# A change to a kernel

A Trainium2 kernel in Tile for eight cores. Each change is traced through the code before it is run; then its result is given, and at the end why.

## The inputs

From the reference program:

~~~python
D_MODEL = 1024
BATCH = 1
SEQ = 2048
DEPTH = 1
N_HEADS = 16
HEAD_DIM = D_MODEL // N_HEADS
N_MIXERS = 2
CHUNK = 64
LEFT_CHUNKS = 8
BAND = (LEFT_CHUNKS + 1) * CHUNK
REL_CLIP = 128
N_REL = (CHUNK - 1) + REL_CLIP + 1
Q_BLOCK = 128
D_FF = int(math.ceil(D_MODEL * 8 / 3 / 256) * 256)
N_A_LAYERS = (DEPTH + N_MIXERS - 1) // N_MIXERS
RMS_EPS = 1e-6
kernel_name = "hybrid_chunkattn_stickbreak_trunk"
_drawn_inputs = setup_float32
def setup_float32(seed: int = 0) -> dict:
    key = jax.random.key(0)
    ks = jax.random.split(key, 12)
    d, f = D_MODEL, D_FF
    nrm = lambda k, shape, fan: jax.random.normal(k, shape, jnp.float32) * (fan ** -0.5)
    gain = lambda k: 1.0 + 0.02 * jax.random.normal(k, (DEPTH, d), jnp.float32)
    return {
        "x": jax.random.normal(ks[0], (BATCH, SEQ, d), jnp.float32),
        "g_pre_mix": gain(ks[1]),
        "g_post_mix": gain(ks[2]),
        "w_qkv": nrm(ks[3], (DEPTH, d, 3 * d), d),
        "w_o": nrm(ks[4], (DEPTH, d, d), d),
        "rel_bias": 0.5 * jax.random.normal(ks[5], (N_A_LAYERS, N_HEADS, N_REL), jnp.float32),
        "g_pre_ffn": gain(ks[6]),
        "g_post_ffn": gain(ks[7]),
        "w_gate": nrm(ks[8], (DEPTH, d, f), d),
        "w_up": nrm(ks[9], (DEPTH, d, f), d),
        "w_down": nrm(ks[10], (DEPTH, f, d), f),
    }
def setup_float32(seed=0):
    import zlib
    import numpy as np
    out = dict(_drawn_inputs(seed))
    spreads = {}
    factors = {'g_post_mix': 3.414, 'g_pre_ffn': 3.305, 'g_post_ffn': 4.957}
    for name, (base, spread) in spreads.items():
        noise = np.random.default_rng([zlib.crc32(name.encode()), seed]).standard_normal(out[name].shape)
        drawn = base * np.exp(spread * noise) if base else spread * noise
        out[name] = __import__('jax').numpy.asarray(drawn.astype(out[name].dtype))
    for name, factor in factors.items():
        out[name] = (out[name] * factor).astype(out[name].dtype)
    return out
def setup_inputs():
    return {k: jnp.asarray(v).astype(jnp.bfloat16) for k, v in setup_float32(0).items()}
~~~

## The kernel

This version passes the check below. Parts that the changes do not touch are left out, as marked.

~~~python
import numpy as np
import concourse.bass as bass
import concourse.tile as tile
from concourse import mybir
from concourse.libnrt import (
    PhysicalAddress,
    get_dma_mask_from_physical,
    logical_to_physical_core_id,
)
BF = mybir.dt.bfloat16
F32 = mybir.dt.float32
ACT = mybir.ActivationFunctionType
ALU = mybir.AluOpType
EPS = 1e-6
H = 16
FF = 2816
NF = 22
FORCE = 0
def input_shard_spec():
    return {"x": (None, ("core_a", "core_b", "hbm"), None)}
def _peer(arm, r):
    lg = arm.logical - arm.logical % 8 + r
    me = logical_to_physical_core_id(arm.logical, arm.node_id_4, trn_type="TRN2")
    phys = logical_to_physical_core_id(lg, arm.node_id_4, trn_type="TRN2")
    pa = PhysicalAddress.from_phys(phys)
    return dict(
        pid=pa.pnc,
        routing_id=pa.rid,
        dma_engine_mask=get_dma_mask_from_physical(me, phys),
    )
def _inc(arm, src):
    lg = arm.logical - arm.logical % 8 + src
    me = logical_to_physical_core_id(arm.logical, arm.node_id_4, trn_type="TRN2")
    phys = logical_to_physical_core_id(lg, arm.node_id_4, trn_type="TRN2")
    return bin(get_dma_mask_from_physical(phys, me)).count("1")
def kernel(tc, ins, outs):
# ... lines 37 to 39 left out
    GROUPS = [list(range(8))]
    POOL, SP = mybir.EngineType.Pool, mybir.EngineType.SP
    from contextlib import ExitStack
    es = ExitStack()
    with es:
        sb = es.enter_context(tc.sbuf_pool(name="sb", bufs=1))
        dr = es.enter_context(
            tc.tile_pool(name="dr", bufs=1, space=bass.MemoryType.DRAM)
        )
        ps = es.enter_context(tc.psum_pool(name="ps", bufs=1))
        def T(name, shape, dtype, offset):
            return sb.tile(shape, dtype, name=name, offset=offset)
        WK, WV, WQ, WO, GA, UP, REST = 0, 16384, 32768, 49152, 65536, 110592, 155648
        cur = [REST]
        def R(name, shape, dtype):
            n = int(np.prod(shape[1:])) * (2 if dtype == BF else 4)
            o = cur[0]
            cur[0] += (n + 31) // 32 * 32
            t = T(name, shape, dtype, o)
            return t
        wk = T("wk", [128, 8, 1024], BF, WK)
        wv = T("wv", [128, 8, 1024], BF, WV)
        wq = T("wq", [128, 8, 1024], BF, WQ)
        wo = T("wo", [128, 8, 1024], BF, WO)
        x_sb = R("x_sb", [128, 2, 1024], BF)
        act0_off = cur[0]
        cur[0] += 5632
        hT = T("hT", [128, 8, 256], BF, act0_off)
        x2 = [x_sb[:, i, :] for i in range(2)]
        gpm = R("gpm", [128, 1024], BF)
        qbd_off = cur[0]
        qbd = R("qbd", [128, 2, 8, 2, 128], BF)
        kt_own = R("kt_own", [128, 8, 256], BF)
# ... lines 73 to 76 left out
        eb = R("eb", [128, H, 2, 128], BF)
        ident = R("ident", [128, 128], BF)
        anti = R("anti", [128, 128], BF)
        gT = R("gT", [128, 16], F32)
# ... lines 81 to 86 left out
        def after(inst, *others):
            for o in others:
                tc.add_manual_dep(
                    inst.ins, o.ins.name,
                    mybir.DependencyInfo(mybir.DependencyClass.Sync, mybir.DependencyReason.DATA),
                    reason="bound the loads in flight",
                )
        def in_order(inst, other):
            tc.add_manual_dep(
                inst.ins, other.ins.name,
                mybir.DependencyInfo(mybir.DependencyClass.NoSync, mybir.DependencyReason.DATA),
                reason="issue the loads in this order",
            )
        stream = []
        def load(dst, src, ahead=4, behind=None):
            d = nc.sync.dma_start(out=dst, in_=src)
            if stream:
                in_order(d, stream[-1])
            if behind is None and len(stream) >= ahead:
                behind = stream[-ahead]
            if behind is not None:
                after(d, behind)
            stream.append(d)
            return d
        rb = T("rb", [H, 192], BF, GA)
        ext = T("ext", [H, 384], BF, GA + 512)
        nb = T("nb", [H, 1], F32, GA + 2048)
        graw = T("graw", [16, 128], BF, GA + 4096)
        x_v = x_d[0].rearrange("(t p) c -> p t c", p=128)
        wqkv_v = wqkv_d[0].rearrange("(k p) c -> p k c", p=128)
        nc.sync.dma_start(out=x_sb[:, 0, :], in_=x_v[:, 0, :])
        nc.scalar.dma_start(out=x_sb[:, 1, :], in_=x_v[:, 1, :])
        nc.sync.dma_start(
            out=graw[0:8, :], in_=ins["g_pre_mix"][0].rearrange("(a b) -> a b", b=128)
        )
        nc.scalar.dma_start(
            out=graw[8:16, :], in_=ins["g_pre_ffn"][0].rearrange("(a b) -> a b", b=128)
        )
        for k0 in range(0, 8, 2):
            load(wk[:, k0 : k0 + 2, :], wqkv_v[:, k0 : k0 + 2, 1024:2048], 99)
        nc.gpsimd.dma_start(out=rb[:], in_=ins["rel_bias"][0])
        warm = T("warm", [128, 128], BF, UP + 4096)
        nc.vector.memset(warm[:], 0.0)
        nc.vector.memset(mhalf, -0.5)
        nc.vector.memset(kt_halo[:], 0.0)
        nc.gpsimd.memset(ext[:], 1.0)
        wps = ps.tile([128, 128], F32, name="wps", tag="acc", bufs=2)
        for _ in range(23):
            nc.tensor.matmul(wps[:], lhsT=warm[:], rhs=warm[:], start=True, stop=True)
        nc.gpsimd.memset(anti[:], 0.0)
        nc.gpsimd.affine_select(
            out=anti[:], in_=anti[:], compare_op=ALU.not_equal, fill=1.0, base=-127,
            pattern=[[1, 128]], channel_multiplier=1,
        )
        nc.gpsimd.memset(ident[:], 0.0)
        nc.gpsimd.affine_select(
            out=ident[:], in_=ident[:], compare_op=ALU.not_equal, fill=1.0, base=0,
            pattern=[[-1, 128]], channel_multiplier=1,
        )
        nc.gpsimd.memset(v_halo[:, 1], 0.0)
        nstat = [0]
        rstd_last = []
        def st_col():
            c = nstat[0]
            nstat[0] += 1
            return stat[:, c : c + 1]
        def rstd_of(last, first=None):
            r, e = st_col(), st_col()
            if first is None:
                nc.gpsimd.tensor_scalar(e, last, EPS, None, ALU.add)
            else:
                f = st_col()
                nc.gpsimd.tensor_scalar(f, first, EPS, None, ALU.add)
                nc.gpsimd.tensor_tensor(e, last, f, ALU.add)
            rstd_last[:] = [nc.gpsimd.tensor_tensor(r, e, mhalf, ALU.pow)]
            return r
        sq = [T(f"sq{t}", [128, 1024], BF, UP + 2048 * t) for t in range(2)]
        dg = [T(f"dg{t}", [128, 128], F32, UP + 4608 + 512 * t) for t in range(2)]
        ones = T("ones", [128, 128], F32, UP + 5632)
        nc.vector.memset(ones[:], 1.0)
        ms = [st_col(), st_col()]
        nc.scalar.activation(sq[0][:], x_sb[:, 0, :], ACT.Square, scale=1.0 / 32, accum_out=ms[0])
        tps = {}
        for t in range(2):
            tt = ps.tile([128, 2, 4, 128], F32, name="tp", tag="st", bufs=2)
            for k0 in (0, 4):
                tps[t, k0] = tp = tt[:, k0 // 4]
                for k in range(4):
                    nc.tensor.matmul(
                        tp[:, k, :], lhsT=x_sb[:, t, (k0 + k) * 128 : (k0 + k + 1) * 128],
                        rhs=anti[:], start=True, stop=True,
                    )
            if t == 0:
                gps = ps.tile([128, 512], F32, name="gps", tag="o", bufs=2)
                nc.tensor.matmul(gps[:, 0:16], lhsT=graw[:], rhs=ident[0:16, 0:16], start=True, stop=True)
                nc.vector.tensor_copy(gT[:], gps[:, 0:16])
        for k in (0, 2):
            for t in range(2):
                dve_h = nc.vector.tensor_tensor(
                    hT[:, k : k + 2, t * 128 : (t + 1) * 128], tps[t, 0][:, k : k + 2],
                    gT[:, k : k + 2].unsqueeze(2).to_broadcast([128, 2, 128]), ALU.mult,
                )
        for t in range(2):
            for k in range(4):
                act_h = nc.scalar.activation(
                    hT[:, 4 + k, t * 128 : (t + 1) * 128], tps[t, 4][:, k], ACT.Copy,
                    scale=gT[:, 4 + k : 5 + k],
                )
        sq_1 = nc.vector.scalar_tensor_tensor(
            sq[1][:], x_sb[:, 1, :], 1.0 / 1024, x_sb[:, 1, :], ALU.mult, ALU.mult, accum_out=ms[1]
        )
        after(sq_1, dve_h)
# ... lines 199 to 203 left out
        ext_d = dr.tile([H, 384], BF, name="ext_d")
# ... lines 205 to 207 left out
        junk = T("junk", [H, 192], F32, GA + 9216)
        def count(v, lo, hi, c):
            o = junk if v.shape[0] == H else junkl
            nc.vector.scalar_tensor_tensor(o[:], v, lo, v, ALU.max, ALU.is_equal, accum_out=cnt[0 : v.shape[0], c : c + 1])
            nc.vector.scalar_tensor_tensor(o[:], v, hi, v, ALU.min, ALU.is_equal, accum_out=cnt[0 : v.shape[0], c + 1 : c + 2])
        one = st_col()
        nc.gpsimd.memset(one, 1.0)
        for k0 in range(0, 8, 2):
# ... lines 216 to 226 left out
        kacc = [ps.tile([128, 2, 256], F32, name="kacc", tag="acc", bufs=2)[:] for j in range(2)]
        kacc2 = ps.tile([128, 2, 2, 256], F32, name="kacc", tag="st", bufs=2)
        kacc += [kacc2[:, 0], kacc2[:, 1]]
        for k0 in range(0, 8, 2):
# ... lines 231 to 236 left out
        rps = ps.tile([128, 512], F32, name="rps", tag="o", bufs=2)
# ... lines 238 to 250 left out
        va = ps.tile([128, 2, 512], F32, name="va", tag="st", bufs=2)
        for n in range(2):
            vacc[0, n] = va[:, n]
            vacc[1, n] = ps.tile([128, 512], F32, name="va", tag="acc", bufs=2)[:]
        for k0 in range(0, 8, 2):
# ... lines 256 to 272 left out
        pieces = []
# ... lines 274 to 277 left out
        ) as cc:
            for arm in tc.SwitchCoreId([POOL], n=256):
                rank = arm.logical % 8
                if rank == 7:
                    cc.wait_entry_barrier(synchronizes=[kt_halo[:], v_halo[:]])
                for i, (own, _, slot) in enumerate(pieces):
                    for d in (1, 2):
# ... lines 285 to 288 left out
                for i, (_, _, slot) in enumerate(pieces):
                    inc = sum(_inc(arm, rank - d) for d in (1, 2) if rank - d >= 0)
                    if inc:
                        cc.wait_inc(
                            cc.sems[i], inc, acquire=[slot(0), slot(1)], expected_ns=(5000, 7000)[i]
                        )
        PB = [
# ... lines 296 to 298 left out
        OT = T("OT", [128, 8, 128], BF, WK + 12288)
# ... lines 300 to 304 left out
        def q_proj(m):
            qa = ps.tile([128, 512], F32, name="qa", tag="acc", bufs=2)
            for k in range(8):
                nc.tensor.matmul(
                    qa[:, 0:256], lhsT=wq[:, k, m * 128 : (m + 1) * 128], rhs=hT[:, k, :],
                    start=(k == 0), stop=(k == 7),
                )
            qv = qa[:, 0:256].rearrange("p (t q) -> p t q", q=128)[:, :, ::-1]
            rv = rbc[:].rearrange("p (t q) -> p t q", q=128)[:, :, ::-1]
            last = nc.vector.scalar_tensor_tensor(qbd[:, :, m, 0, :], qv, 0.125, rv, ALU.mult, ALU.mult)
            return last
        def kt_tile(i, m):
            if i < 4:
                return kt_halo[:, i // 2, m, (i % 2) * 128 : (i % 2 + 1) * 128]
            return kt_own[:, m, (i - 4) * 128 : (i - 3) * 128]
        def v_tile(i, h):
            if i < 4:
                return v_halo[:, i // 2, i % 2, h, :]
            return v_own[:, i - 4, h, :]
        npb = [0]
        pbuf = {}
        def scores(qt, m):
            pair = PB[npb[0] // 2 % 5]
            npb[0] += 1
            P = pbuf[qt, m] = pair[:, m % 2]
            half = [slice(0, 64), slice(64, 128)]
            s = ps.tile([128, 2, 4, 128], F32, name="s", tag="st", bufs=2)
# ... lines 332 to 342 left out
            s = ps.tile([128, 2, 4, 128], F32, name="s", tag="st", bufs=2)
# ... lines 344 to 353 left out
        def bias(qt, m, *behind):
            P = pbuf[qt, m]
            ebv = eb[:, 2 * m : 2 * m + 2, ::-1, :].rearrange("p h t q -> p t h q")
            after(nc.vector.tensor_tensor(P[:, 3:5], P[:, 3:5], ebv, ALU.mult), *behind)
        ops = {}
        on_done = {}
        def pv(qt, m):
            P = pbuf[qt, m]
            if m % 2 == 0:
                ops[qt] = ps.tile([128, 4, 65], F32, name="o", tag="acc" if qt and m >= 4 else "o", bufs=2)
# ... lines 364 to 378 left out
        def out_steps(qt, On, OT, mg, tag="acc", behind=None):
            for half in range(2):
                tp = ps.tile([128, 4, 128], BF, name="tpo", tag=tag, bufs=2)
# ... lines 382 to 387 left out
            for n in range(2):
                ma = ps.tile([128, 512], F32, name="ma", tag="acc", bufs=2)
# ... lines 390 to 417 left out
            nc.vector.tensor_scalar(h2[:], x2[qt], r2, None, ALU.mult)
        def out_proj(*args):
            for _ in out_steps(*args):
                pass
        def ffn_in(qt, tag="acc"):
            for half in range(2):
                tp2 = ps.tile([128, 4, 128], BF, name="tp2", tag=tag, bufs=2)
                for k in range(4):
                    nc.tensor.transpose(tp2[:, k, :], h2[:, (4 * half + k) * 128 : (4 * half + k + 1) * 128], ident[:])
                nc.vector.tensor_tensor(
                    h2T[qt][:, 4 * half : 4 * half + 4], tp2[:],
                    gT[:, 8 + 4 * half : 12 + 4 * half].unsqueeze(2).to_broadcast([128, 4, 128]), ALU.mult,
                )
        nth = [0]
        def ffn_up(rt, j):
            if j % 2:
                a = ps.tile([128, 2, 2, 128], F32, name="gu", tag="acc", bufs=2)
            else:
                a = ps.tile([128, 2, 2, 2, 128], F32, name="gu", tag="st", bufs=2)[:, 0]
            for gi, w in enumerate((wg, wu)):
                for c in range(2):
                    f = 2 * j + c
                    for k in range(8):
                        nc.tensor.matmul(
                            a[:, gi, c, :], lhsT=w[:, k, f * 128 : (f + 1) * 128], rhs=h2T[rt][:, k, :],
                            start=(k == 0), stop=(k == 7),
                        )
            t = th[nth[0] % 2]
            nth[0] += 1
            nc.scalar.activation(t[:], a[:, 0], ACT.Tanh, scale=0.5)
            nc.vector.scalar_tensor_tensor(t[:], t[:], 1.0, a[:, 0], ALU.add, ALU.mult)
            nc.vector.scalar_tensor_tensor(
                act[rt][:, 2 * j : 2 * j + 2, :], t[:], 0.5, a[:, 1], ALU.mult, ALU.mult
            )
        def with_true_max():
            for t in range(2):
                nc.sync.dma_start(out=x_sb[:, t, :], in_=x_v[:, t, :])
            a0 = act[0][:].rearrange("p a b -> p (a b)")
            a1 = act[1][:].rearrange("p a b -> p (a b)")
            fon = [a0[:, 0:1024], a0[:, 1024:2048]]
            P = a0[:, 2048:2688]
            PT = a1[:, 2048:2688].rearrange("p (t q) -> p t q", q=128)
            tab = a1[:, 0:2048].rearrange("p (h t k) -> p h t k", h=8, t=2)
            frb, fext = a0[0:H, 2048:2240], a0[0:H, 2240:2624]
            rbd = ins["rel_bias"][0]
            nc.sync.dma_start(out=frb, in_=rbd)
            nc.sync.dma_start(
                out=b191[:], in_=bass.AP(rbd.tensor, rbd.offset + 191, [[0, 128], [192, H]]),
                allow_slow_non_contiguous=True,
            )
            nc.vector.tensor_copy(fext[:, 64:256], frb)
            nc.vector.tensor_copy(fext[:, 0:64], frb[:, 0:1].to_broadcast([H, 64]))
            nc.vector.tensor_copy(fext[:, 256:384], frb[:, 191:192].to_broadcast([H, 128]))
            fext_d = dr.tile([H, 384], BF, name="fext_d")
            nc.sync.dma_start(out=fext_d[:], in_=fext)
            fd = fext_d[:]
            far = stat[:, nstat[0] : nstat[0] + H]
            nstat[0] += H
            nc.vector.tensor_copy(far, b191[:])
            absent = []
            for slot in range(2):
                c = st_col()
                nc.vector.tensor_scalar(c, v_halo[:, slot, 0, 0, 64:65], -1.0, 3e38, ALU.add, ALU.mult)
                absent.append(c)
            here = st_col()
            nc.vector.memset(here, 0.0)
            ma, mb = st_col(), st_col()
            for g in range(2):
                nc.sync.dma_start(
                    out=tab, in_=bass.AP(fd.tensor, fd.offset + 384 * 8 * g, [[1, 128], [384, 8], [1, 256]])
                )
                for qt in range(2):
                    for hh in range(8):
                        h = 8 * g + hh
                        m, a = h // 2, h % 2
                        sab = ps.tile([128, 2, 4, 128], F32, name="sab", tag="st", bufs=2)
                        sa, sc = sab[:, 0], sab[:, 1]
                        for t in range(5):
                            s_t = sa[:, t] if t < 4 else sc[:, 0]
                            nc.tensor.matmul(
                                s_t, lhsT=qbd[64 * a : 64 * a + 64, qt, m, 0, :],
                                rhs=kt_tile(qt + t, m)[64 * a : 64 * a + 64], start=True, stop=True
                            )
                        for t in range(5):
                            s_t = sa[:, t] if t < 4 else sc[:, 0]
                            mk = absent[(qt + t) // 2] if qt + t < 4 else here
                            if t < 3:
                                nc.vector.tensor_scalar(s_t, s_t, far[:, h : h + 1], mk, ALU.add, ALU.add)
                            else:
                                nc.vector.scalar_tensor_tensor(s_t, s_t, mk, tab[:, hh, 4 - t], ALU.add, ALU.add)
                        nc.vector.memset(sa[64:128, 0, 64:128], -3e38)
                        nc.vector.memset(sc[0:64, 0, 0:64], -3e38)
                        nc.vector.tensor_reduce(ma, sa.rearrange("p t k -> p (t k)"), mybir.AxisListType.X, ALU.max)
                        nc.vector.tensor_reduce(mb, sc[:, 0], mybir.AxisListType.X, ALU.max)
                        nc.vector.tensor_scalar(ma, ma, mb, -1.0, ALU.max, ALU.mult)
                        nc.scalar.activation(P[:, 0:512], sa.rearrange("p t k -> p (t k)"), ACT.Exp, bias=ma)
                        nc.scalar.activation(P[:, 512:640], sc[:, 0], ACT.Exp, bias=ma)
                        pt = ps.tile([128, 8, 128], BF, name="pt", tag="acc", bufs=2)
                        for t in range(5):
                            nc.tensor.transpose(pt[:, t], P[:, t * 128 : (t + 1) * 128], ident[:])
                        nc.vector.tensor_copy(PT, pt[:, 0:5])
                        o = ps.tile([128, 4, 65], F32, name="fo", tag="acc", bufs=2)
                        for t in range(5):
                            nc.tensor.matmul(
                                o[:, 0], lhsT=PT[:, t], rhs=v_tile(qt + t, h), start=(t == 0), stop=(t == 4)
                            )
                        lv = linv[qt][:, h : h + 1]
                        nc.vector.reciprocal(lv, o[:, 0, 64:65])
                        nc.vector.tensor_scalar(fon[qt][:, h * 64 : h * 64 + 64], o[:, 0, 0:64], lv, None, ALU.mult)
            for qt in range(2):
                out_proj(
                    qt, fon[qt], a1[:, 0:1024].rearrange("p (k q) -> p k q", q=128), a1[:, 1024:2048]
                )
                ffn_in(qt)
            for qt in range(2):
                for j in range(NF // 2):
                    ffn_up(qt, j)
        def wdt(f):
            return (wd_k[:, f] if f < 8 else wd_v[:, f - 8] if f < 16 else wd_q[:, f - 16])
        order = list(range(16, NF)) + list(range(8, 16)) + list(range(8))
        def down_mms(rt, n, ya):
            for i, f in enumerate(order):
                nc.tensor.matmul(
                    ya[:], lhsT=act[rt][:, f, :], rhs=wdt(f)[:, n * 512 : (n + 1) * 512],
                    start=(i == 0), stop=(i == NF - 1),
                )
        def ffn_down(rt, ya_done=None):
            parts = []
            for n in range(2):
                sl = slice(n * 512, (n + 1) * 512)
                if n == 0 and ya_done is not None:
                    ya = ya_done
                else:
                    ya = ps.tile([128, 512], F32, name="ya", tag="acc", bufs=2)
                    down_mms(rt, n, ya)
                c = st_col()
                nc.scalar.activation(junk3[:, sl], ya[:], ACT.Square, scale=1.0 / 32, accum_out=c)
                nc.vector.tensor_tensor(yg[:, sl], ya[:], gpf[:, sl], ALU.mult)
                parts.append(c)
            r = rstd_of(parts[1], parts[0])
            for n in range(2):
                sl = slice(n * 512, (n + 1) * 512)
                nc.vector.scalar_tensor_tensor(oo0[:, sl], yg[:, sl], r, x2[rt][:, sl], ALU.mult, ALU.add)
        ARMS = [POOL, SP]
        def gather_first(cc):
            out_v = out[0].rearrange("(r t p) c -> p r t c", t=2, p=128)
            for arm in tc.SwitchCoreId(ARMS, n=256):
                rank = arm.logical % 8
                if rank:
                    cc.remote_dma(recv0[:, rank], oo0[:], remote_sem=cc.sems[rank % 2], **_peer(arm, 0))
                else:
                    cc.wait_entry_barrier(synchronizes=[recv0[:, 1:]] + [g[:] for g in recv1])
                    nc.sync.dma_start(out=out_v[:, 0, 0], in_=oo0[:])
                    for first in (2, 1):
                        cc.wait_inc(
                            cc.sems[first % 2], sum(_inc(arm, s) for s in range(first, 8, 2)),
                            acquire=[recv0[:, first::2]],
                        )
                        for s in range(first, 8, 2):
                            nc.sync.dma_start(out=out_v[:, s, 0], in_=recv0[:, s])
        def down_pieces(cc):
            for w in (2, 4):
                step = 128 // w
                nc.vector.tensor_tensor(
                    pair[w][:].rearrange("p (a b) -> p a b", a=w),
                    ident[:, 0:step].unsqueeze(1).to_broadcast([128, w, step]),
                    ident[:, step : 2 * step].unsqueeze(1).to_broadcast([128, w, step]), ALU.add,
                )
                for i in range(2, w):
                    nc.vector.tensor_tensor(
                        pair[w][:].rearrange("p (a b) -> p a b", a=w), pair[w][:].rearrange("p (a b) -> p a b", a=w),
                        ident[:, i * step : (i + 1) * step].unsqueeze(1).to_broadcast([128, w, step]), ALU.add,
                    )
            rps2 = ps.tile([128, 512], F32, name="rps2", tag="o", bufs=2)
            def finish(i, w, ya):
                nw = 1024 // w
                c, e, r = (late[:, 3 * i + j : 3 * i + j + 1] for j in range(3))
                nc.tensor.matmul(rps2[:, i : i + 1], lhsT=pair[w][:], rhs=c, start=True, stop=True)
                nc.scalar.activation(e, rps2[:, i : i + 1], ACT.Sqrt, bias=eps[:], scale=1.0)
                nc.vector.tensor_tensor(yg[:, 0:nw], ya[:, 0:nw], gpfc[w][:], ALU.mult)
                nc.vector.reciprocal(r, e)
                nc.vector.scalar_tensor_tensor(oo1[i][:], yg[:, 0:nw], r, x2c[i][:], ALU.mult, ALU.add)
                gather_piece(cc, i, pieces1[i][0], w)
            before = None
            for i, (q0, w) in enumerate(pieces1):
                nr, nw = 128 // w, 1024 // w
                ya = ps.tile([128, 512], F32, name="ya", tag="acc", bufs=2)
                for j, f in enumerate(order):
                    if j == 6 and before:
                        finish(*before)
                    for n in range(w):
                        nc.tensor.matmul(
                            ya[nr * n : nr * n + nr, 0:nw], lhsT=act[1][:, f, q0 : q0 + nr],
                            rhs=wdt(f)[:, n * nw : (n + 1) * nw], start=(j == 0), stop=(j == NF - 1),
                            tile_position=(0, nr * n),
                        )
                nc.scalar.activation(
                    junk3[:, 0:nw], ya[:, 0:nw], ACT.Square, scale=1.0 / 32, accum_out=late[:, 3 * i : 3 * i + 1]
                )
                before = (i, w, ya)
            finish(*before)
        def gather_piece(cc, i, q0, w):
            nr, nw = 128 // w, 1024 // w
            rows = out[0].rearrange("(s q) c -> s q c", s=8)[:, 128 + q0 : 128 + q0 + nr, :]
            got = recv1[i]
            even_odd = cc.sems[2 * i + 2 : 2 * i + 4]
            for arm in tc.SwitchCoreId(ARMS, n=256):
                rank = arm.logical % 8
                if rank and w == 2:
                    cc.remote_dma(got[:, rank], oo1[i][:], remote_sem=even_odd[rank % 2], **_peer(arm, 0))
                elif rank:
                    b, g = rank // 2, rank % 2
                    for n in range(w):
                        cc.remote_dma(
                            got[nr * b : nr * b + nr, g, n * nw : (n + 1) * nw], oo1[i][nr * n : nr * n + nr],
                            remote_sem=even_odd[rank % 2], **_peer(arm, 0),
                        )
                else:
                    nc.sync.dma_start(out=rows[0].rearrange("q (n c) -> n q c", n=w), in_=oo1[i][:])
                    for first in (2, 1):
                        block = got[:, first::2] if w == 2 else got[nr * (first // 2) : 128, first % 2]
                        cc.wait_inc(
                            even_odd[first % 2],
                            sum(_inc(arm, s) for s in range(first, 8, 2)) * (1 if w == 2 else w),
                            acquire=[block],
                        )
                        if w == 2:
                            for n in range(w):
                                nc.sync.dma_start(
                                    out=rows[first::2, :, n * nw : (n + 1) * nw].rearrange("s q c -> q s c"),
                                    in_=block[nr * n : nr * n + nr],
                                )
                        else:
                            nc.sync.dma_start(out=rows[first::2], in_=block)
        q_proj(0)
        q_proj(1)
        scores(0, 0)
        q_last = q_proj(2)
        wo_v = wo_d[0].rearrange("(k p) c -> p k c", p=128)
        for k0 in (0, 4):
            after(load(wo[:, k0 : k0 + 4], wo_v[:, k0 : k0 + 4], 99), q_last)
        load(gpm[:], ins["g_post_mix"][0].partition_broadcast(128), 99)
        g_v = ins["w_gate"][0].rearrange("(k p) c -> p k c", p=128)
        u_v = ins["w_up"][0].rearrange("(k p) c -> p k c", p=128)
        for c0 in range(0, FF, 352):
            load(wg[:, :, c0 : c0 + 352], g_v[:, :, c0 : c0 + 352])
            load(wu[:, :, c0 : c0 + 352], u_v[:, :, c0 : c0 + 352])
        for m in range(1, 6):
            scores(0, m)
# ... lines 667 to 669 left out
        for m in range(8):
            bias(0, m, q_last)
            nc.gpsimd.memset(pbuf[0, m][0:64, 4, :, 0:64], 0.0)
        h2 = T("h2", [128, 1024], BF, WQ + 12288)
        h2T = [T("h2T0", [128, 8, 128], BF, WQ + 14336), None]
        act = [T("act0", [128, NF, 128], BF, act0_off), None]
        d_v = ins["w_down"][0].rearrange("(f p) c -> p f c", p=128)
        wd_q = T("wd_q", [128, 6, 1024], BF, WQ)
        for f in range(0, 6, 2):
            load(wd_q[:, f : f + 2], d_v[:, 16 + f : 18 + f])
        steps = out_steps(0, On[:], OT[:], mg[:], behind=(1, 3))
        for m in range(4):
# ... lines 682 to 691 left out
        for _ in range(3):
# ... lines 693 to 700 left out
        for _ in steps:
            pass
        for _ in range(1 + 6):
            next(steps1)
        ffn_in(0, "o")
        for _ in steps1:
# ... lines 707 to 713 left out
        for f in range(0, 8, 2):
            load(wd_v[:, f : f + 2], d_v[:, 8 + f : 10 + f])
        wd_k = T("wd_k", [128, 8, 1024], BF, WK)
        for f in range(0, 8, 2):
            load(wd_k[:, f : f + 2], d_v[:, f : f + 2])
        act[1] = T("act1", [128, NF, 128], BF, eb_off)
        ffn_up(0, 9)
        ffn_up(0, 10)
        count(linv[0][:], 1e-25, 1e10, 0)
        count(linv[1][:], 1e-25, 1e10, 2)
        fps = ps.tile([128, 512], F32, name="fps", tag="o", bufs=2)
        nc.tensor.matmul(fps[0:1, 0:6], lhsT=one, rhs=cnt[:], start=True, stop=True)
        tot = st_col()
        nc.vector.tensor_reduce(tot[0:1], fps[0:1, 0:6], mybir.AxisListType.X, ALU.add)
        nc.vector.tensor_scalar(flag[:], tot[0:1], float(4 * 128 * H + 2 * 192 * H + FORCE), None, ALU.not_equal)
        for j in range(NF // 2):
            ffn_up(1, j)
        ya_first = ps.tile([128, 512], F32, name="ya_first", tag="o", bufs=2)
        down_mms(0, 0, ya_first)
        unsafe = nc.values_load(flag[0:1, 0:1], min_val=0, max_val=1)
        with tc.If(unsafe == 1, preferred_fallthrough_block=True):
            with_true_max()
            down_mms(0, 0, ya_first)
        recv0 = T("recv0", [128, 8, 1024], BF, WO)
        gpf = T("gpf", [128, 1024], BF, qbd_off + 5632)
        load(gpf[:], ins["g_post_ffn"][0].partition_broadcast(128), 99)
        oo0 = T("oo0", [128, 1024], BF, qbd_off + 7680)
        yg = T("yg", [128, 1024], BF, qbd_off + 11776)
        junk3 = T("junk3", [128, 1024], BF, qbd_off + 13824)
        pieces1 = ((0, 2), (64, 4), (96, 4))
        recv1 = [
            T("recv1_0", [128, 8, 512], BF, GA), T("recv1_1", [128, 2, 1024], BF, GA + 8192),
            T("recv1_2", [128, 2, 1024], BF, GA + 12288),
        ]
        x2c = [T(f"x2c{i}", [128, 1024 // w], BF, UP + 1024 * i) for i, (_, w) in enumerate(pieces1)]
        oo1 = [T(f"oo1_{i}", [128, 1024 // w], BF, UP + 3072 + 1024 * i) for i, (_, w) in enumerate(pieces1)]
        gpfc = {w: T(f"gpfc{w}", [128, 1024 // w], BF, UP + 6144 + 512 * w) for w in (2, 4)}
        pair = {w: T(f"pair{w}", [128, 128], F32, UP + 9216 + 256 * w) for w in (2, 4)}
        late = T("late", [128, 10], F32, UP + 10752)
        eps = T("eps", [128, 1], F32, UP + 10816)
        gpfd = ins["g_post_ffn"][0]
        for i, (q0, w) in enumerate(pieces1):
            nr, nw = 128 // w, 1024 // w
            if i < 2:
                load(gpfc[w][:], bass.AP(gpfd.tensor, gpfd.offset, [[nw, w], [0, nr], [1, nw]]), 99)
            for n in range(w):
                load(x2c[i][nr * n : nr * n + nr], x_sb[q0 : q0 + nr, 1, n * nw : (n + 1) * nw], 99)
        nc.vector.memset(eps[:], EPS)
        nc.scalar.activation(late[:, 9:10], eps[:], ACT.Sqrt)
        ffn_down(0, ya_first)
        with tc.collective(
            replica_groups=GROUPS, shared_outs=[recv0[:, 1:]] + [g[:] for g in recv1], sems=8,
            alternate_barrier_sems=True,
        ) as cc:
            gather_first(cc)
            down_pieces(cc)
        assert nstat[0] <= 79, nstat[0]
~~~

## The check

Each version is built for the chip and then run in the instruction-level simulator with its race detector on. The run must end, and the outputs must be finite and agree with the reference within bounds. A version can fail by a data race, a semaphore race, a deadlock, NaN or inf, wrong values, a read of memory that it has not written, or a refusal by the build. The simulator fills memory that was never written with NaN and refuses most reads of bytes that still belong to an earlier tile. Tile gives a tile its slot at its first write; tiles of one tag take their slots in the order in which the code first writes them, while other ready work may be reordered; a deadlock over slots is found when the kernel is built.

## Change 1, to the kernel above

~~~diff
--- before.py
+++ after.py
@@ -524,6 +524,8 @@
                         lv = linv[qt][:, h : h + 1]
                         nc.vector.reciprocal(lv, o[:, 0, 64:65])
                         nc.vector.tensor_scalar(fon[qt][:, h * 64 : h * 64 + 64], o[:, 0, 0:64], lv, None, ALU.mult)
+            for k0 in (0, 4):
+                nc.sync.dma_start(out=wo[:, k0 : k0 + 4], in_=wo_v[:, k0 : k0 + 4])
             for qt in range(2):
                 out_proj(
                     qt, fon[qt], a1[:, 0:1024].rearrange("p (k q) -> p k q", q=128), a1[:, 1024:2048]
@@ -535,105 +537,80 @@
         def wdt(f):
             return (wd_k[:, f] if f < 8 else wd_v[:, f - 8] if f < 16 else wd_q[:, f - 16])
         order = list(range(16, NF)) + list(range(8, 16)) + list(range(8))
-        def down_mms(rt, n, ya):
-            for i, f in enumerate(order):
-                nc.tensor.matmul(
-                    ya[:], lhsT=act[rt][:, f, :], rhs=wdt(f)[:, n * 512 : (n + 1) * 512],
-                    start=(i == 0), stop=(i == NF - 1),
-                )
-        def ffn_down(rt, ya_done=None):
-            parts = []
-            for n in range(2):
-                sl = slice(n * 512, (n + 1) * 512)
-                if n == 0 and ya_done is not None:
-                    ya = ya_done
-                else:
-                    ya = ps.tile([128, 512], F32, name="ya", tag="acc", bufs=2)
-                    down_mms(rt, n, ya)
-                c = st_col()
-                nc.scalar.activation(junk3[:, sl], ya[:], ACT.Square, scale=1.0 / 32, accum_out=c)
-                nc.vector.tensor_tensor(yg[:, sl], ya[:], gpf[:, sl], ALU.mult)
-                parts.append(c)
-            r = rstd_of(parts[1], parts[0])
-            for n in range(2):
-                sl = slice(n * 512, (n + 1) * 512)
-                nc.vector.scalar_tensor_tensor(oo0[:, sl], yg[:, sl], r, x2[rt][:, sl], ALU.mult, ALU.add)
-        ARMS = [POOL, SP]
-        def gather_first(cc):
-            out_v = out[0].rearrange("(r t p) c -> p r t c", t=2, p=128)
-            for arm in tc.SwitchCoreId(ARMS, n=256):
-                rank = arm.logical % 8
-                if rank:
-                    cc.remote_dma(recv0[:, rank], oo0[:], remote_sem=cc.sems[rank % 2], **_peer(arm, 0))
-                else:
-                    cc.wait_entry_barrier(synchronizes=[recv0[:, 1:]] + [g[:] for g in recv1])
-                    nc.sync.dma_start(out=out_v[:, 0, 0], in_=oo0[:])
-                    for first in (2, 1):
-                        cc.wait_inc(
-                            cc.sems[first % 2], sum(_inc(arm, s) for s in range(first, 8, 2)),
-                            acquire=[recv0[:, first::2]],
-                        )
-                        for s in range(first, 8, 2):
-                            nc.sync.dma_start(out=out_v[:, s, 0], in_=recv0[:, s])
-        def down_pieces(cc):
+        pieces = ((0, 0, 2), (0, 64, 2), (1, 0, 2), (1, 64, 4), (1, 96, 4))
+        def prep():
             for w in (2, 4):
-                step = 128 // w
-                nc.vector.tensor_tensor(
-                    pair[w][:].rearrange("p (a b) -> p a b", a=w),
-                    ident[:, 0:step].unsqueeze(1).to_broadcast([128, w, step]),
-                    ident[:, step : 2 * step].unsqueeze(1).to_broadcast([128, w, step]), ALU.add,
-                )
-                for i in range(2, w):
+                nr, nw = 128 // w, 1024 // w
+                load(gpfc[w][:], bass.AP(gpfd.tensor, gpfd.offset, [[nw, w], [0, nr], [1, nw]]), 99)
+                pv_ = pair[w][:].rearrange("p (a b) -> p a b", a=w)
+                for i in range(1, w):
                     nc.vector.tensor_tensor(
-                        pair[w][:].rearrange("p (a b) -> p a b", a=w), pair[w][:].rearrange("p (a b) -> p a b", a=w),
-                        ident[:, i * step : (i + 1) * step].unsqueeze(1).to_broadcast([128, w, step]), ALU.add,
-                    )
-            rps2 = ps.tile([128, 512], F32, name="rps2", tag="o", bufs=2)
-            def finish(i, w, ya):
+                        pv_, ident[:, 0:nr].unsqueeze(1).to_broadcast([128, w, nr]) if i == 1 else pv_,
+                        ident[:, i * nr : (i + 1) * nr].unsqueeze(1).to_broadcast([128, w, nr]), ALU.add,
+                    )
+            for i, (rt, q0, w) in enumerate(pieces):
+                nr, nw = 128 // w, 1024 // w
+                for n in range(w):
+                    load(x2c[i][nr * n : nr * n + nr], x_sb[q0 : q0 + nr, rt, n * nw : (n + 1) * nw], 99)
+        def down_mms(i, ya, before=None):
+            rt, q0, w = pieces[i]
+            nr, nw = 128 // w, 1024 // w
+            for j, f in enumerate(order):
+                if j == 6 and before:
+                    before()
+                for n in range(w):
+                    nc.tensor.matmul(
+                        ya[nr * n : nr * n + nr, 0:nw], lhsT=act[rt][:, f, q0 : q0 + nr],
+                        rhs=wdt(f)[:, n * nw : (n + 1) * nw], start=(j == 0), stop=(j == NF - 1),
+                        tile_position=(0, nr * n),
+                    )
+        def down_pieces(cc, ya):
+            sums = ps.tile([128, 512], F32, name="sums", tag="o", bufs=2)
+            def square(i, ya):
+                nw = 1024 // pieces[i][2]
+                nc.scalar.activation(
+                    junk3[:, 0:nw], ya[:, 0:nw], ACT.Square, scale=1.0 / 32, accum_out=late[:, 3 * i : 3 * i + 1]
+                )
+            def finish(i, ya):
+                w = pieces[i][2]
                 nw = 1024 // w
                 c, e, r = (late[:, 3 * i + j : 3 * i + j + 1] for j in range(3))
-                nc.tensor.matmul(rps2[:, i : i + 1], lhsT=pair[w][:], rhs=c, start=True, stop=True)
-                nc.scalar.activation(e, rps2[:, i : i + 1], ACT.Sqrt, bias=eps[:], scale=1.0)
+                nc.tensor.matmul(sums[:, i : i + 1], lhsT=pair[w][:], rhs=c, start=True, stop=True)
+                nc.scalar.activation(e, sums[:, i : i + 1], ACT.Sqrt, bias=eps[:], scale=1.0)
                 nc.vector.tensor_tensor(yg[:, 0:nw], ya[:, 0:nw], gpfc[w][:], ALU.mult)
                 nc.vector.reciprocal(r, e)
-                nc.vector.scalar_tensor_tensor(oo1[i][:], yg[:, 0:nw], r, x2c[i][:], ALU.mult, ALU.add)
-                gather_piece(cc, i, pieces1[i][0], w)
-            before = None
-            for i, (q0, w) in enumerate(pieces1):
-                nr, nw = 128 // w, 1024 // w
-                ya = ps.tile([128, 512], F32, name="ya", tag="acc", bufs=2)
-                for j, f in enumerate(order):
-                    if j == 6 and before:
-                        finish(*before)
-                    for n in range(w):
-                        nc.tensor.matmul(
-                            ya[nr * n : nr * n + nr, 0:nw], lhsT=act[1][:, f, q0 : q0 + nr],
-                            rhs=wdt(f)[:, n * nw : (n + 1) * nw], start=(j == 0), stop=(j == NF - 1),
-                            tile_position=(0, nr * n),
-                        )
-                nc.scalar.activation(
-                    junk3[:, 0:nw], ya[:, 0:nw], ACT.Square, scale=1.0 / 32, accum_out=late[:, 3 * i : 3 * i + 1]
-                )
-                before = (i, w, ya)
-            finish(*before)
-        def gather_piece(cc, i, q0, w):
+                nc.vector.scalar_tensor_tensor(mine[i], yg[:, 0:nw], r, x2c[i][:], ALU.mult, ALU.add)
+                gather_piece(cc, i)
+            for i in range(len(pieces)):
+                square(i, ya)
+                if i + 1 < len(pieces):
+                    nxt = ps.tile([128, 512], F32, name="ya", tag="acc", bufs=2)
+                    down_mms(i + 1, nxt, lambda: finish(i, ya))
+                    ya = nxt
+                else:
+                    finish(i, ya)
+        def gather_piece(cc, i):
+            rt, q0, w = pieces[i]
             nr, nw = 128 // w, 1024 // w
-            rows = out[0].rearrange("(s q) c -> s q c", s=8)[:, 128 + q0 : 128 + q0 + nr, :]
-            got = recv1[i]
-            even_odd = cc.sems[2 * i + 2 : 2 * i + 4]
-            for arm in tc.SwitchCoreId(ARMS, n=256):
+            rows = out[0].rearrange("(s q) c -> s q c", s=8)[:, 128 * rt + q0 : 128 * rt + q0 + nr, :]
+            got = recv[i]
+            even_odd = cc.sems[2 * i : 2 * i + 2]
+            for arm in tc.SwitchCoreId([POOL, SP], n=256):
                 rank = arm.logical % 8
                 if rank and w == 2:
-                    cc.remote_dma(got[:, rank], oo1[i][:], remote_sem=even_odd[rank % 2], **_peer(arm, 0))
+                    cc.remote_dma(got[:, rank], mine[i], remote_sem=even_odd[rank % 2], **_peer(arm, 0))
                 elif rank:
                     b, g = rank // 2, rank % 2
                     for n in range(w):
                         cc.remote_dma(
-                            got[nr * b : nr * b + nr, g, n * nw : (n + 1) * nw], oo1[i][nr * n : nr * n + nr],
+                            got[nr * b : nr * b + nr, g, n * nw : (n + 1) * nw], mine[i][nr * n : nr * n + nr],
                             remote_sem=even_odd[rank % 2], **_peer(arm, 0),
                         )
                 else:
-                    nc.sync.dma_start(out=rows[0].rearrange("q (n c) -> n q c", n=w), in_=oo1[i][:])
+                    if i == 0:
+                        cc.wait_entry_barrier(synchronizes=into)
+                    if w == 4:
+                        nc.sync.dma_start(out=rows[0].rearrange("q (n c) -> n q c", n=w), in_=mine[i])
                     for first in (2, 1):
                         block = got[:, first::2] if w == 2 else got[nr * (first // 2) : 128, first % 2]
                         cc.wait_inc(
@@ -644,8 +621,8 @@
                         if w == 2:
                             for n in range(w):
                                 nc.sync.dma_start(
-                                    out=rows[first::2, :, n * nw : (n + 1) * nw].rearrange("s q c -> q s c"),
-                                    in_=block[nr * n : nr * n + nr],
+                                    out=rows[first % 2 :: 2, :, n * nw : (n + 1) * nw].rearrange("s q c -> q s c"),
+                                    in_=got[nr * n : nr * n + nr, first % 2 :: 2],
                                 )
                         else:
                             nc.sync.dma_start(out=rows[first::2], in_=block)
@@ -717,6 +694,14 @@
         for f in range(0, 8, 2):
             load(wd_k[:, f : f + 2], d_v[:, f : f + 2])
         act[1] = T("act1", [128, NF, 128], BF, eb_off)
+        x2c = [T(f"x2c{i}", [128, 1024 // w], BF, WO + 1024 * i) for i, (_, _, w) in enumerate(pieces)]
+        gpfc = {w: T(f"gpfc{w}", [128, 1024 // w], BF, WO + 4096 + 512 * w) for w in (2, 4)}
+        pair = {w: T(f"pair{w}", [128, 128], F32, WO + 7168 + 256 * w) for w in (2, 4)}
+        late = T("late", [128, 16], F32, WO + 9216)
+        eps = T("eps", [128, 1], F32, WO + 9280)
+        gpfd = ins["g_post_ffn"][0]
+        prep()
+        nc.vector.memset(eps[:], EPS)
         ffn_up(0, 9)
         ffn_up(0, 10)
         count(linv[0][:], 1e-25, 1e10, 0)
@@ -729,42 +714,27 @@
         for j in range(NF // 2):
             ffn_up(1, j)
         ya_first = ps.tile([128, 512], F32, name="ya_first", tag="o", bufs=2)
-        down_mms(0, 0, ya_first)
+        down_mms(0, ya_first)
         unsafe = nc.values_load(flag[0:1, 0:1], min_val=0, max_val=1)
         with tc.If(unsafe == 1, preferred_fallthrough_block=True):
             with_true_max()
-            down_mms(0, 0, ya_first)
-        recv0 = T("recv0", [128, 8, 1024], BF, WO)
-        gpf = T("gpf", [128, 1024], BF, qbd_off + 5632)
-        load(gpf[:], ins["g_post_ffn"][0].partition_broadcast(128), 99)
-        oo0 = T("oo0", [128, 1024], BF, qbd_off + 7680)
-        yg = T("yg", [128, 1024], BF, qbd_off + 11776)
-        junk3 = T("junk3", [128, 1024], BF, qbd_off + 13824)
-        pieces1 = ((0, 2), (64, 4), (96, 4))
-        recv1 = [
-            T("recv1_0", [128, 8, 512], BF, GA), T("recv1_1", [128, 2, 1024], BF, GA + 8192),
-            T("recv1_2", [128, 2, 1024], BF, GA + 12288),
-        ]
-        x2c = [T(f"x2c{i}", [128, 1024 // w], BF, UP + 1024 * i) for i, (_, w) in enumerate(pieces1)]
-        oo1 = [T(f"oo1_{i}", [128, 1024 // w], BF, UP + 3072 + 1024 * i) for i, (_, w) in enumerate(pieces1)]
-        gpfc = {w: T(f"gpfc{w}", [128, 1024 // w], BF, UP + 6144 + 512 * w) for w in (2, 4)}
-        pair = {w: T(f"pair{w}", [128, 128], F32, UP + 9216 + 256 * w) for w in (2, 4)}
-        late = T("late", [128, 10], F32, UP + 10752)
-        eps = T("eps", [128, 1], F32, UP + 10816)
-        gpfd = ins["g_post_ffn"][0]
-        for i, (q0, w) in enumerate(pieces1):
-            nr, nw = 128 // w, 1024 // w
-            if i < 2:
-                load(gpfc[w][:], bass.AP(gpfd.tensor, gpfd.offset, [[nw, w], [0, nr], [1, nw]]), 99)
-            for n in range(w):
-                load(x2c[i][nr * n : nr * n + nr], x_sb[q0 : q0 + nr, 1, n * nw : (n + 1) * nw], 99)
-        nc.vector.memset(eps[:], EPS)
-        nc.scalar.activation(late[:, 9:10], eps[:], ACT.Sqrt)
-        ffn_down(0, ya_first)
+            prep()
+            nc.vector.memset(eps[:], EPS)
+            down_mms(0, ya_first)
+        nc.scalar.activation(late[:, 15:16], eps[:], ACT.Sqrt)
+        yg = T("yg", [128, 512], BF, UP)
+        junk3 = T("junk3", [128, 512], BF, UP + 1024)
+        mine, recv, into = [], [], []
+        for i, (_, _, w) in enumerate(pieces):
+            if w == 2:
+                recv.append(T(f"recv{i}", [128, 8, 512], BF, GA + 8192 * i))
+                mine.append(recv[i][:, 0])
+                into.append(recv[i][:, 1:])
+            else:
+                recv.append(T(f"recv{i}", [128, 2, 1024], BF, GA + 8192 * i - 4096 * (i == 4)))
+                mine.append(T(f"mine{i}", [128, 256], BF, UP + 2048 + 512 * i)[:])
+                into.append(recv[i][:])
         with tc.collective(
-            replica_groups=GROUPS, shared_outs=[recv0[:, 1:]] + [g[:] for g in recv1], sems=8,
-            alternate_barrier_sems=True,
+            replica_groups=GROUPS, shared_outs=into, sems=2 * len(pieces), alternate_barrier_sems=True
         ) as cc:
-            gather_first(cc)
-            down_pieces(cc)
-        assert nstat[0] <= 79, nstat[0]
+            down_pieces(cc, ya_first)
~~~

### Trace

1. Hunks in order.
- `with_true_max` gains two `nc.sync.dma_start(out=wo[...])` before `out_proj`. They write tile `wo` (WO, 16384 bytes) late.
- `ffn_down` and `gather_first` go. `pieces` becomes five entries, with new `prep`, `down_mms(i, ya, before)`, `down_pieces(cc, ya)` and `gather_piece(cc, i)`. The PSUM tags are "o" (`sums`) and "acc" (`ya`).
- The gather's output reads change to `got[..., first % 2 :: 2]`, which includes row block 0.
- After `act[1]`, the tiles `x2c`, `gpfc`, `pair`, `late` and `eps` are placed at WO, and `prep()` and the memset run before `ffn_up(0, 9)`.
- After the flag, `down_mms(0, ya_first)` runs. The If body is `with_true_max`, `prep`, memset, `down_mms`. Then `yg`, `junk3`, `mine` and `recv` are placed on UP and GA. The collective has 10 semaphores.

2. Down matmuls. For piece 0, `(0, 0, 2)`, nr=64 and nw=512. n=0 writes partitions 0-63 and n=1 writes 64-127, each 512 fp32, which is one bank. Piece 3, `(1, 64, 4)`, has nr=32 and nw=256, at partitions 0, 32, 64 and 96. Does one group's `start` clear another's bits? The Trainium skill's PSUM page gives the zero region as the bank times the quadrants written, and the groups here use separate quadrants. The f order is 16..21, 8..15, 0..7, so 22 trips, and `stop` falls at j=21. This closes.

3. The closure `lambda: finish(i, ya)`. It is called at j=6 inside `down_mms(i + 1, nxt, ...)`, while `ya = nxt` runs only after that call returns. At i=0 it finishes `ya_first`, at i=2 the second "acc" tile, and i=4 takes the else branch directly. The right tile is read each time.

4. PSUM slots. The "o" tag sees `fps`, `ya_first`, `sums`. `fps` has its last read in the `tensor_reduce`, so `sums` can take that slot while `ya_first` is live. For "acc", at most two `ya` are live: piece i until `finish(i)`, and piece i+1. Piece i+2 starts after `finish(i)` has been written. There is no circle here.

5. Bytes at WO. `x2c` 0-2 fill 0..3072, `x2c3` 3072..3584, `x2c4` 4096..4608. `gpfc[2]` is at 5120..6144, `gpfc[4]` at 6144..6656. `pair[2]` is at 7680..8192, `pair[4]` at 8192..8704. `late` is at 9216..9280 and `eps` at 9280..9284. The last `late` column in `finish` is 3*4+2=14, and column 15 is the Sqrt warm-up. None overlap each other.

6. Bytes at GA and UP. `recv0..2` are at 0, 8192 and 16384 (8192 each), `recv3` at 24576..28672, `recv4` at 28672..32768; GA has 45056. At UP, `yg` is 0..1024, `junk3` 1024..2048, `mine3` 3584..4096 and `mine4` 4096..4608. All are declared after the If, past the last `ffn_up`, so `wg` and `wu` are finished with by then.

7. The gather. Rank 0 with w=2 and first=2 waits for ranks 2, 4, 6, then reads `got[..., 0::2]`, which includes slot 0. Who wrote slot 0? `finish` writes `mine[i]`, which is `recv[i][:, 0]`, just before `gather_piece`. No remote writes slot 0, since only ranks 1..7 send. `rows[0::2]` and the block both have shape [64, 4, 512]. For w=4, slot `(b, g) = (0, 0)` is unused, and rank 0's own rows go out from `mine[i]`. Semaphore pairs 0-1 up to 8-9 fit `sems=2 * len(pieces)`. The barrier at i=0 covers the whole of `into`. This closes by those lines.

8. Values. `prep` copies x2 from `x_sb` after `steps` and `steps1` have run, and adds ident blocks: for w=4, 0+1, then 2, then 3. `gpfc` repeats columns n*nw per group. `finish` multiplies by both. On the normal path these agree with the earlier piece code.

9. Now `wo` against the new tiles. Last use of `wo` on the normal path: `out_steps` for both row tiles (body partly left out), before `prep()`. Does the program access `wo` later? Yes: `with_true_max` is traced inside the `tc.If` and holds `nc.sync.dma_start(out=wo[:, k0 : k0 + 4], ...)`, the same tile object as `wo = T("wo", ..., WO)`. In the version before, nothing lay over WO until `recv0`, which is declared after the If. Here `x2c0` is at WO+0, inside `wo[:, 0]`.

10. What does Tile do with that? A tile's release depends on all its accessors, and the tile that takes its bytes gets them at its first write, after that release. The accessors of `wo` now include the two reload DMAs inside the If. So `wo` is released only after the If block.
- First write of `x2c[0]`: `load(x2c[i][...], x_sb[...])` in the first `prep()`. It needs WO+0..1024, so it waits for the release of `wo`, thus for the If.
- The If is scheduled as one unit. It contains the second `prep()`, which writes the same `x2c[0]`, so it must come after the first write of `x2c[0]`.
Each waits for the other. `gpfc`, `pair` and `eps` make the same circle, since each is written before and inside the If.

11. Could a reordering open the circle? Delaying the first `prep()` past the If would put an earlier write of `x2c` after a later write of the same tile, which the tracked write order forbids. The flag is a run-time value, so a branch that is never taken is still traced and still counts as an accessor. Could the release be placed before the reload? No: a tile's release depends on all its accessors, and the reload is one of them. The printed lines give no second tile named for the reloaded weights.

12. Other fallback tiles: `qbd`, `kt_halo`, `v_halo`, `gpm`, `ident` and `x_sb` get no new overlap before the If; `yg`, `junk3` and `recv` come later. `load` inside the If chains to `stream[-1]` outside it; the effect of such a manual edge is not settled by the printed lines.

13. Weighing: the matmul groups, gather, semaphores and byte maps close. One fault stands: `wo` is kept alive by the If while tiles over its bytes are first written before the If and written again inside it. It lies in the build's scheduling, so it would be met before any simulated run. The remaining doubt is how the pool treats tiles with explicit offsets. The forecast is a deadlock over the bytes at WO, found when the kernel is built.

Verdict before the run: it deadlocks (chance of passing: 20 in 100).

### Result

The version deadlocked.

~~~text
concourse.bass_interp.DeadlockException: Deadlock detected!
Tile pair2_2684 (needed by I-2689, InstTensorTensor from kernel.py::547) is waiting for a slot of tag 'offset=56832 bytes=512 bufs=1 align_bytes=32' of pool 'sb' (bufs=1); live tiles on the bytes of that tag's free slots: wo_105.
Tile pair4_2685 (needed by I-2691, InstTensorTensor from kernel.py::547) is waiting for a slot of tag 'offset=57344 bytes=512 bufs=1 align_bytes=32' of pool 'sb' (bufs=1); live tiles on the bytes of that tag's free slots: wo_105.
Tile eps_2687 (needed by I-2708, InstMemset from kernel.py::704) is waiting for a slot of tag 'offset=58432 bytes=32 bufs=1 align_bytes=32' of pool 'sb' (bufs=1); live tiles on the bytes of that tag's free slots: wo_105.
Tile recv0_5292 (needed by I-5299, InstRemoteDMABroadcastHostgenTriggerAnt from kernel.py::737) is waiting for a slot of tag 'offset=65536 bytes=8192 bufs=1 align_bytes=32' of pool 'sb' (bufs=1); live tiles on the bytes of that tag's free slots: wg_361.
Tile recv1_5293 (needed by I-5299, InstRemoteDMABroadcastHostgenTriggerAnt from kernel.py::737) is waiting for a slot of tag 'offset=73728 bytes=8192 bufs=1 align_bytes=32' of pool 'sb' (bufs=1); live tiles on the bytes of that tag's free slots: wg_361.
Tile recv2_5294 (needed by I-5299, InstRemoteDMABroadcastHostgenTriggerAnt from kernel.py::737) is waiting for a slot of tag 'offset=81920 bytes=8192 bufs=1 align_bytes=32' of pool 'sb' (bufs=1); live tiles on the bytes of that tag's free slots: wg_361.
Tile recv3_5295 (needed by I-5299, InstRemoteDMABroadcastHostgenTriggerAnt from kernel.py::737) is waiting for a slot of tag 'offset=90112 bytes=4096 bufs=1 align_bytes=32' of pool 'sb' (bufs=1); live tiles on the bytes of that tag's free slots: wg_361.
[cut]
~~~

## Trying a fix

Steps 9 and 10 found this: wo_105 holds the bytes of pair2, pair4 and eps at 56832, 57344 and 58432, through its reload inside the If. The recv0 to recv3 lines, on wg_361, follow behind it. The reload needs bytes already live across the If: wd_k's.

~~~diff
--- before.py
+++ after.py
@@ -451,4 +451,5 @@
             )
         def with_true_max():
+            nonlocal wo
             for t in range(2):
                 nc.sync.dma_start(out=x_sb[:, t, :], in_=x_v[:, t, :])
@@ -525,4 +526,5 @@
                         nc.vector.reciprocal(lv, o[:, 0, 64:65])
                         nc.vector.tensor_scalar(fon[qt][:, h * 64 : h * 64 + 64], o[:, 0, 0:64], lv, None, ALU.mult)
+            wo = wd_k
             for k0 in (0, 4):
                 nc.sync.dma_start(out=wo[:, k0 : k0 + 4], in_=wo_v[:, k0 : k0 + 4])
@@ -532,4 +534,6 @@
                 )
                 ffn_in(qt)
+            for k0 in (0, 4):
+                nc.sync.dma_start(out=wd_k[:, k0 : k0 + 4], in_=d_v[:, k0 : k0 + 4])
             for qt in range(2):
                 for j in range(NF // 2):
~~~

The old wo then has its last use before prep(), so the tiles at WO get their bytes before the If. wd_k has the same shape, [128, 8, 1024], is unused by the fallback until down_mms, and is reloaded from d_v before it. The left-out body of out_steps likely reads the name wo, which now means wd_k. Risks are that guess, the loads chained across the If, and faults behind the cut message; a pass is more likely than not. Chance of passing: 77 in 100.

The patched version passed the check.

The run confirms that the circle at WO is gone and that the patch cures it; it was not run on a chip. The first down matmuls read `wd_k` before the reload overwrites it. No printed line shows that the run took the fallback. "The reload needs" `wd_k`'s bytes is too strong: moving the tiles of `prep()` off WO, to bytes that no tile holds at that point, would also open this circle; the printed lines do not show that such bytes exist. It gives up keeping `wd_k` intact: the fallback loads it twice more.

## Why change 1 failed

The rule comes from the check's description and the message: a tile gets its slot at its first write, and the bytes of a live tile are not free. An access traced inside the If keeps a tile live whether or not the branch is taken, and the If is ordered as one unit.

Before the change, `recv0` lay over WO but was declared after the If, so nothing had to take those bytes while the If was still ahead.

On a chip. The build stops while the instructions are being ordered, so no program exists and nothing reaches a chip.

The trace in hindsight. Steps 9 and 10 decided it. The byte maps of steps 5 and 6 recount correctly.

Step 8 is false in "`finish` multiplies by both" if that takes in `x2c`: it multiplies by `gpfc[w]` and `r`, and adds `x2c[i]` with `ALU.add`.

Step 7's shape [64, 4, 512] is that of the two operands of the copy, `rows[0::2]` after its column slice and rearrange and the matching slice of `got`; `rows[0::2]` itself is [4, 64, 1024]. `block`, which the code only acquires there, is `got[:, 2::2]`, [128, 3, 512], so the step's sentence is false of the names it uses.

Step 9's last normal use of `wo` rests on `out_steps`, partly left out. The message settles step 13's doubt about tiles with explicit offsets. The patched version keeps `load` inside the If and is built, which settles step 12's doubt for this build. `x2c` and `gpfc` are not in the part of the message that is printed; their waits are likely.

To carry over. When new tiles are laid over an older tile's bytes ahead of a Tile `If`, check whether the rarely taken body still names the older tile and also reads or writes the new ones; an untaken branch still counts as an access when the build orders instructions.
